# A change to a kernel

A Trainium2 kernel in Tile. Each change is traced through the code before it is run; then its result is given, and at the end why.

## The inputs

From the reference program:

~~~python
D_MODEL = 2048
BATCH = 1
SEQ = 256
DEPTH = 2
MIX_WIDTH = 2048
CONV_WIDTH = 1024
CONV_KERNEL = 31
MOBA_HEADS = 8
MOBA_HEAD_DIM = 128
MOBA_WIDTH = MOBA_HEADS * MOBA_HEAD_DIM
MOBA_BLOCK = 256
MOBA_TOPK = 3
MOBA_QCHUNK = 32
EVEN_IN = 3 * CONV_WIDTH + 4 * MOBA_WIDTH
DSA_HEADS = 16
DSA_HEAD_DIM = 128
DSA_WIDTH = DSA_HEADS * DSA_HEAD_DIM
Q_LORA = 512
KV_LORA = 256
IDX_HEADS = 16
IDX_DIM = 64
DSA_TOPK_MAX = 256
DSA_QCHUNK = 128
ODD_IN = Q_LORA + KV_LORA + IDX_DIM + IDX_HEADS + DSA_WIDTH
N_EVEN = (DEPTH + 1) // 2
N_ODD = DEPTH // 2
EPS = 1e-6
DEPTH_2 = 1
N_DN_HEADS = 8
DN_HEAD_DIM = 128
DN_WIDTH = N_DN_HEADS * DN_HEAD_DIM
N_FOURIER_GROUPS = 8
FOURIER_GROUP_DIM = 128
FOURIER_WIDTH = N_FOURIER_GROUPS * FOURIER_GROUP_DIM
CONV_WIDTH_2 = 5
CHUNK = 64
D_FF = 4 * D_MODEL
N_BRANCHES = 2
SPLIT_SIZES = (DN_WIDTH, DN_WIDTH, DN_WIDTH, DN_WIDTH, FOURIER_WIDTH, 4 * N_DN_HEADS, N_BRANCHES * D_MODEL)
IN_WIDTH = int(sum(SPLIT_SIZES))
def setup_inputs(seed=0):
    out = dict(first_inputs(seed))
    for name, value in second_inputs(seed + 1).items():
        if name != "x":
            out[name + "_2"] = value
    return out
def setup_inputs(seed=0):
    import zlib
    import numpy as np
    out = dict(_drawn_inputs(seed))
    spreads = {}
    factors = {'even_norm': 7.755,
     'even_b_glu': 8.0,
     'even_b_dw': 6.25,
     'even_conv_ln_g': 8.0,
     'even_conv_ln_b': 8.0,
     'even_b_pw': 7.255,
     'odd_norm': 4.294,
     'odd_q_norm': 5.846,
     'odd_kv_norm': 8.0,
     'odd_ik_ln_g': 5.805,
     'odd_ik_ln_b': 6.809,
     'g_mix_2': 4.341,
     'g_dn_head_2': 22.498,
     'g_mlp_2': 12.021,
     'g_final_2': 8.425}
    for name, (base, spread) in spreads.items():
        noise = np.random.default_rng([zlib.crc32(name.encode()), seed]).standard_normal(out[name].shape)
        drawn = base * np.exp(spread * noise) if base else spread * noise
        out[name] = jnp.asarray(drawn.astype(out[name].dtype))
    for name, factor in factors.items():
        out[name] = (out[name] * factor).astype(out[name].dtype)
    return out
~~~

## The kernel

This version passes the check below. Parts that the changes do not touch are left out, as marked.

~~~python
import math
from functools import partial
from contextlib import ExitStack
import numpy as np
import concourse.bass as bass
import concourse.tile as tile
from concourse import mybir
from concourse._compat import with_exitstack
F32 = mybir.dt.float32
F32R = mybir.dt.float32r
BF16 = mybir.dt.bfloat16
AF = mybir.ActivationFunctionType
ALU = mybir.AluOpType
AX = mybir.AxisListType
PSUM = bass.MemoryType.PSUM
P = 128
T = 256
D = 2048
EPS = 1e-6
EPS2 = 128 * EPS * EPS
NEG = -1e30
GONE = -3e38
RK, RB = 2, 5
WK, WB = 2, 3
PACE = 1.4
DB = 7
PACE2 = 0.57
Y1, Y2 = 8, 8
ORD = ((0, 1, 2, 3), (4, 5, 6, 7, 8, 9))
COLS = [
# ... lines 31 to 34 left out
COL_AT = {}
# ... lines 36 to 39 left out
NCOLS = _n
@with_exitstack
def body(ctx: ExitStack, tc: tile.TileContext, I, out, stop=None, dbg=None):
    nc = tc.nc
    cst = ctx.enter_context(tc.tile_pool(name="cst", bufs=1))
    wp = ctx.enter_context(tc.tile_pool(name="wp", bufs=3))
    act = ctx.enter_context(tc.tile_pool(name="act", bufs=4))
    tmp = ctx.enter_context(tc.tile_pool(name="tmp", bufs=2))
    pan = ctx.enter_context(tc.tile_pool(name="pan", bufs=2, space=PSUM))
    pms = ctx.enter_context(tc.tile_pool(name="pms", bufs=4, space=PSUM))
    g0 = cst.tile([P, 16], F32, name="g0")
    with tc.high_priority():
        nc.sync.dma_start(g0, I["cols"][:, 0:16])
    cols = cst.tile([P, NCOLS], F32, name="cols")
    nc.gpsimd.dma_start(cols, I["cols"])
    kons = cst.tile([P, 128 + 384], F32, name="kons")
# ... lines 56 to 58 left out
    ones = cst.tile([P, P], F32, name="ones")
    nc.vector.memset(ones, 1.0)
    eps = cst.tile([P, 1], F32, name="eps")
    nc.vector.memset(eps, EPS)
    eps2 = cst.tile([P, 1], F32, name="eps2")
    nc.vector.memset(eps2, EPS2)
    def col(name, j, n=1):
        o, _ = COL_AT[name]
        return cols[:, o + j : o + j + n]
    blk = ExitStack()
    b1 = blk.enter_context(tc.tile_pool(name="b1", bufs=1))
    xres = b1.tile([P, 2, D], F32, name="xres")
    def ms(name, tag="ms"):
        return pms.tile([P, 512], F32, name=name, tag=tag, bufs=2)
    def mb(name):
        return ms(name, "mb")
    def ps_panel(name):
        return pan.tile([P, 2, 512], F32, name=name, tag="pan")
    aside, due = [], [0.0]
    def split_w(raw, nk, ncol, name):
        with tc.high_priority():
            hi = wp.tile([P, WK, 512], F32R, name=f"wh_{name}", tag="wh", bufs=WB)
            lo = wp.tile([P, WK, 512], F32R, name=f"wl_{name}", tag="wl", bufs=WB)
# ... lines 82 to 94 left out
    behind, paid = [], [0.0]
    def run_behind(us=None):
        paid[0] += us or 0
        while behind and (us is None or paid[0] > 0):
            try:
                paid[0] -= next(behind[0])
            except StopIteration:
                behind.pop(0)
        if not behind:
            paid[0] = 0.0
    def finish_aside():
        while aside:
            aside.pop(0)()
    uid = [0]
    here = [b1]
    def gemm(W, c0, ncol, kts, xs, mode, ps, before=None):
        n = len(kts)
        at = 0
        rk = 2 if before else RK
        for s in range(0, n, rk):
            grp = kts[s : s + rk]
            uid[0] += 1
            if before and s % 4 == 0:
                before(s // 4)
            with tc.high_priority():
                raw = wp.tile([P, RK, 512], F32, name=f"wr_{uid[0]}", tag="wr", bufs=RB)
                nc.sync.dma_start(
                    raw[:, : len(grp), :ncol],
                    W[grp[0] * P : (grp[-1] + 1) * P, c0 : c0 + ncol].rearrange(
                        "(k p) c -> p k c", p=P
                    ),
                )
            for u in range(0, len(grp), WK):
                sub = grp[u : u + WK]
                wh, wl = split_w(raw[:, u : u + len(sub), :ncol], len(sub), ncol, f"{uid[0]}_{u}")
                for k, kt in enumerate(sub):
                    xh, xl = xs(kt)
                    first, last = at == 0, at == n - 1
                    at += 1
                    if mode == "A":
                        for tt in range(2):
                            o = ps[:, tt, :ncol]
                            t0, t1 = tt * P, (tt + 1) * P
                            nc.tensor.matmul(o, xh[:, t0:t1], wh[:, k, :], start=first, stop=False)
                            nc.tensor.matmul(o, xh[:, t0:t1], wl[:, k, :], start=False, stop=False)
                            nc.tensor.matmul(o, xl[:, t0:t1], wh[:, k, :], start=False, stop=last)
                    else:
                        for j in range((ncol + P - 1) // P):
                            m = min(P, ncol - j * P)
                            o = ps[:m, j // 2, (j % 2) * T : (j % 2 + 1) * T]
                            c = slice(j * P, j * P + m)
                            st = first and j % 2 == 0
                            nc.tensor.matmul(o, wh[:, k, c], xh, start=st, stop=False, skip_group_check=True)
                            nc.tensor.matmul(o, wh[:, k, c], xl, start=False, stop=False, skip_group_check=True)
                            nc.tensor.matmul(o, wl[:, k, c], xh, start=False, stop=last, skip_group_check=True)
    def panel_pair(name, dt=F32R, tag="x"):
        h = act.tile([P, 4, T], dt, name=f"{name}h", tag=f"{tag}h")
        l = act.tile([P, 4, T], dt, name=f"{name}l", tag=f"{tag}l")
        return h, l
    def lookup(pairs):
        return lambda kt: (pairs[kt // 4][0][:, kt % 4, :], pairs[kt // 4][1][:, kt % 4, :])
    def split(hi, lo, src):
        nc.scalar.copy(hi, src)
        nc.vector.tensor_sub(lo, src, hi.bitcast(F32))
    def rsqrt_of(o, ss, n, add=EPS):
        uid[0] += 1
        w = ss.shape[1]
        pool = here[0] if w > 2 else tmp
        a = pool.tile([P, w], F32, name=f"rs_{uid[0]}", tag=f"rs{w}", bufs=1 if w > 2 else 2)
        nc.scalar.activation(o, ss, AF.Abs_reciprocal_sqrt, scale=1.0 / n, bias=eps if add == EPS else eps2)
        nc.vector.scalar_tensor_tensor(a, ss, n * add, o, ALU.add, ALU.mult)
        nc.vector.scalar_tensor_tensor(a, a, -0.5 / n, o, ALU.mult, ALU.mult)
        nc.vector.scalar_tensor_tensor(o, a, 1.5, o, ALU.add, ALU.mult)
    def row_bcast(r, name):
        rb = cst.tile([P, 512], F32, name=name, tag="rbc", bufs=2)
        ps = ms(f"{name}_ps")
        for tt in range(2):
            dg = tmp.tile([P, P], F32, name=f"{name}_dg{tt}", tag="dg")
            nc.vector.tensor_scalar(dg, ident, r[:, tt : tt + 1], None, op0=ALU.mult)
            nc.tensor.matmul(ps[:, tt * P : (tt + 1) * P], ones, dg, start=True, stop=True)
        nc.scalar.copy(rb[:, 0:T], ps[:, 0:T])
        nc.scalar.copy(rb[:, T : 2 * T], ps[:, 0:T])
        return rb
    def mul_rows(o, ps, rb):
        with tc.high_priority():
            nc.vector.tensor_tensor(
                o.rearrange("p (a b) t -> p a (b t)", a=2), ps, rb[:, None, :].to_broadcast([P, 2, 512]), op=ALU.mult
            )
# ... lines 183 to 199 left out
    def attend(name, qT, kT, v0, v1, bias, scale):
# ... lines 201 to 203 left out
        S = b1.tile([P, 384], F32, name=f"{name}_S", tag="att_s", bufs=2)
        nc.vector.tensor_add(S, s[:, 0:384], bias)
        m = b1.tile([P, 8], F32, name=f"{name}_m", tag="att_m", bufs=2)
        cut = (slice(0, 128), slice(128, 384))
        for tt in range(2):
            nc.vector.tensor_reduce(m[:, tt : tt + 1], S[:, cut[tt]], AX.X, ALU.max)
        nc.vector.tensor_scalar(m[:, 2:4], m[:, 0:2], -scale, None, op0=ALU.mult)
        for tt in range(2):
# ... lines 212 to 216 left out
        for tt in range(2):
# ... lines 218 to 221 left out
        PT = b1.tile([P, 384], F32, name=f"{name}_PT", tag="att_p", bufs=2)
# ... lines 223 to 227 left out
    def out_proj(W, kts, xs, name, gain, res, old=None):
        old = old or (lambda tt, p: res[:, tt, p * 512 : (p + 1) * 512])
        ss = cst.tile([P, 2, 4], F32, name=f"{name}_ss", tag="ss", bufs=2)
        pairs = []
        for p in range(4):
# ... lines 233 to 235 left out
            for tt in range(2):
                nc.vector.tensor_add(res[:, tt, c], ps[:, tt, :], old(tt, p))
                sq = tmp.tile([P, 512], BF16, name=f"{name}_sq{p}{tt}", tag="sq")
# ... lines 239 to 243 left out
    def rstd_of(ss, name, n=D):
        t = cst.tile([P, 2], F32, name=f"{name}_sum", tag="rsum", bufs=2)
        r = cst.tile([P, 2], F32, name=f"{name}_r", tag=f"{name}_r")
        nc.vector.tensor_reduce(t, ss, AX.X, ALU.add)
        rsqrt_of(r, t, n)
        return r
    def done(name, srcs):
        if stop == name:
            for o, s in srcs:
                nc.sync.dma_start(o, s)
            return True
        return False
    start = ExitStack()
    e0 = start.enter_context(tc.tile_pool(name="ev0", bufs=1))
    xp = []
    acc = e0.tile([P, 4, T], F32, name="sumsq")
    def load_x(p):
        raw = e0.tile([P, 4, T], F32, name=f"xraw{p}", tag="xraw", bufs=4)
        pr = panel_pair(f"x0_{p}")
# ... lines 263 to 273 left out
        else:
            sq = e0.tile([P, 4, T], F32, name=f"xsq{p}", tag="xsq", bufs=2)
# ... lines 276 to 281 left out
    ps = ms("ev_ss")
    for j in range(4):
        nc.tensor.matmul(ps[:, 0:T], ones, acc[:, j, :], start=j == 0, stop=j == 3)
    rb = cst.tile([P, 512], F32, name="ev_rb", tag="rbc", bufs=2)
    rsqrt_of(rb[:, 0:T], ps[:, 0:T], D)
    nc.scalar.copy(rb[:, T : 2 * T], rb[:, 0:T])
    rt = cst.tile([P, 2], F32, name="ev_rt")
    ps = ms("ev_rt_ps")
    for tt in range(2):
        nc.tensor.transpose(ps[:, tt * P : (tt + 1) * P], rb[:, tt * P : (tt + 1) * P], ident)
    for tt in range(2):
        nc.scalar.copy(rt[:, tt : tt + 1], ps[:, tt * P : tt * P + 1])
    start.close()
    with tc.tile_pool(name="ev", bufs=2) as ev:
        W = I["even_w_in"]
        u, cacc = [], []
        def tap(o, i, w):
            nc.vector.scalar_tensor_tensor(o, i, col("w_dw", w), o, ALU.mult, ALU.add)
        for p in range(2):
# ... lines 301 to 303 left out
            uv = ev.tile([P, 4, T], F32, name=f"u{p}", tag="u")
# ... lines 305 to 307 left out
            sg = ev.tile([P, 4, T], F32, name=f"sg{p}", tag="sg", bufs=1)
# ... lines 309 to 316 left out
            ca = ev.tile([P, 4, T], F32, name=f"ca{p}", tag="ca")
# ... lines 318 to 327 left out
        for lst, c0, nm in ((q, 3072, "q"), (k, 4096, "k")):
            for p in range(2):
                ps = ps_panel(f"e{nm}{p}")
                gemm(W, c0 + p * 512, 512, K16, xs, "B", ps)
                t = ev.tile([P, 4, T], F32, name=f"e{nm}_{p}", tag=f"e{nm}")
                mul_rows(t, ps, rb)
                lst.append(t)
        for p in range(2):
            ps = ps_panel(f"ev{p}")
            gemm(W, 5120 + p * 512, 512, K16, xs, "A", ps)
            t = ev.tile([P, 2, 512], F32, name=f"ev_{p}", tag="evv")
# ... lines 339 to 341 left out
        for tt in range(2):
# ... lines 343 to 350 left out
        for p in range(2):
            ps = ps_panel(f"agate{p}")
            gemm(W, 2048 + p * 512, 512, K16, xs, "B", ps)
            t = ev.tile([P, 4, T], F32, name=f"ag_{p}", tag="ag")
# ... lines 355 to 361 left out
        mu = ev.tile([P, T], F32, name="ln_mu_sb", tag="mu", bufs=1)
# ... lines 363 to 370 left out
        rl = ev.tile([P, T], F32, name="ln_r", tag="mu", bufs=1)
        rsqrt_of(rl, vps[:, 0:T], 1024)
        cp = []
        for p in range(2):
# ... lines 375 to 380 left out
            ch = ev.tile([P, 4, T], F32R, name=f"ch{p}", tag="ek")
            cl = ev.tile([P, 4, T], F32R, name=f"cl{p}", tag="u")
# ... lines 383 to 385 left out
        for p in range(2):
            ps = ps_panel(f"bgate{p}")
            gemm(W, 6144 + p * 512, 512, K16, xs, "B", ps)
            t = ev.tile([P, 4, T], F32, name=f"bg_{p}", tag="sg", bufs=1)
# ... lines 390 to 394 left out
        cs = lookup(cp)
# ... lines 396 to 410 left out
    rt = rstd_of(ss, "odd")
    rb = row_bcast(rt, "od_rb")
    with tc.tile_pool(name="od", bufs=2) as od:
        W = I["odd_w_in"]
        ps = ps_panel("cq")
        gemm(W, 0, 512, K16, xs, "A", ps)
        st = od.tile([P, 24], F32, name="od_st", tag="st", bufs=1)
        def rms_scale(ps, c0, n, at):
            for tt in range(2):
                sq = tmp.tile([P, 512], BF16, name=f"lsq{at}{tt}", tag="sq")
                nc.scalar.activation(
                    sq[:, :n], ps[:, tt, c0 : c0 + n], AF.Square, scale=rt[:, tt : tt + 1],
                    accum_out=st[:, at + tt : at + tt + 1],
                )
            rsqrt_of(st[:, at + 2 : at + 4], st[:, at : at + 2], n)
            nc.vector.tensor_mul(st[:, at + 2 : at + 4], st[:, at + 2 : at + 4], rt)
            return st[:, at + 2 : at + 4]
        r = rms_scale(ps, 0, 512, 0)
        lat = od.tile([P, 2, 512], F32, name="cqn", tag="ok")
        for tt in range(2):
            nc.vector.tensor_scalar(lat[:, tt, :], ps[:, tt, :], r[:, tt : tt + 1], None, op0=ALU.mult)
        cqp = (od.tile([P, 4, T], F32R, name="cqh", tag="cqh", bufs=1),
               od.tile([P, 4, T], F32R, name="cql", tag="cql", bufs=1))
        transposed_pair(cqp, [lat[:, 0, :], lat[:, 1, :]], lambda kt: col("q_norm", kt), 0, 4)
        ps = ps_panel("ckv")
        gemm(W, 512, 336, K16, xs, "A", ps)
        r = rms_scale(ps, 0, 256, 4)
        lat2 = od.tile([P, 2, 384], F32, name="ckvn", tag="ov")
        for tt in range(2):
            nc.vector.tensor_scalar(lat2[:, tt, 0:256], ps[:, tt, 0:256], r[:, tt : tt + 1], None, op0=ALU.mult)
        kvp = (od.tile([P, 2, T], F32R, name="kvh", tag="kvh", bufs=1),
               od.tile([P, 2, T], F32R, name="kvl", tag="kvl", bufs=1))
        iw = od.tile([P, 2, 16], F32, name="iw", tag="iw", bufs=1)
        for tt in range(2):
            nc.vector.tensor_scalar(
                iw[:, tt, :], ps[:, tt, 320:336], rt[:, tt : tt + 1], 16 ** -0.5 * 64 ** -0.5, op0=ALU.mult, op1=ALU.mult
            )
            a = lat2[:, tt, 256:320]
            nc.scalar.activation(
                a, ps[:, tt, 256:320], AF.Copy, scale=rt[:, tt : tt + 1], accum_out=st[:, 8 + tt : 9 + tt]
            )
        nc.vector.tensor_scalar(st[:, 10:12], st[:, 8:10], 1.0 / 64, None, op0=ALU.mult)
        for tt in range(2):
            a = lat2[:, tt, 256:320]
            nc.vector.tensor_scalar(a, a, st[:, 10 + tt : 11 + tt], None, op0=ALU.subtract)
            nc.scalar.activation(lat2[:, tt, 320:384], a, AF.Square, accum_out=st[:, 12 + tt : 13 + tt])
        rsqrt_of(st[:, 14:16], st[:, 12:14], 64)
        for tt in range(2):
# ... lines 459 to 461 left out
        transposed_pair(kvp, [lat2[:, 0, :], lat2[:, 1, :]], lambda kt: col("kv_norm", kt), 0, 2)
        ips = ms("ikT_ps")
        for tt in range(2):
            nc.tensor.transpose(ips[:, tt * P : (tt + 1) * P], lat2[:, tt, 256:384], ident)
        ikT = od.tile([P, T], F32, name="ikT", tag="ikT", bufs=1)
        nc.scalar.activation(ikT, ips[:, 0:T], AF.Identity, scale=col("ik_g", 0), bias=col("ik_b", 0))
        cqs = lambda kt: (cqp[0][:, kt, :], cqp[1][:, kt, :])
        kvs = lambda kt: (kvp[0][:, kt, :], kvp[1][:, kt, :])
        iq = []
        for p in range(2):
            ps = ps_panel(f"iq{p}")
            gemm(I["odd_w_iq"], p * 512, 512, [0, 1, 2, 3], cqs, "B", ps)
            t = od.tile([P, 4, T], F32, name=f"iq_{p}", tag="oq")
            nc.scalar.copy(t.rearrange("p (a b) t -> p a (b t)", a=2), ps)
            iq.append(t)
        sc = od.tile([P, 384], F32, name="sc", tag="sc", bufs=1)
        for h in range(16):
            t = iq[h // 8][:, (h % 8) // 2, :]
            b = (h % 2) * 64
            ps = (ms if h % 2 else mb)(f"ix{h}")
            nc.tensor.matmul(ps[:, 0:128], t[b : b + 64, 0:128], ikT[b : b + 64, 0:128], start=True, stop=True)
            nc.tensor.matmul(ps[:, 128:384], t[b : b + 64, 128:256], ikT[b : b + 64, :], start=True, stop=True)
            rl = b1.tile([P, 384], F32, name=f"rl{h}", tag="att_s", bufs=2)
            nc.scalar.activation(rl, ps[:, 0:384], AF.Relu)
            prev = cmask if h == 0 else sc
            for tt, c in ((0, slice(0, 128)), (1, slice(128, 384))):
                nc.vector.scalar_tensor_tensor(
                    sc[:, c], rl[:, c], iw[:, tt, h : h + 1], prev[:, c], ALU.mult, ALU.add
                )
        m8 = od.tile([P, 2, 8], F32, name="m8", tag="m8", bufs=1)
        for _ in range(8):
            for tt, c in ((0, slice(0, 128)), (1, slice(128, 384))):
                nc.vector.max(out=m8[:, tt, :], in_=sc[:, c])
                nc.vector.match_replace(out=sc[:, c], in_to_replace=m8[:, tt, :], in_values=sc[:, c], imm_value=GONE)
# ... lines 496 to 498 left out
        for p in range(4):
            ps = ps_panel(f"og{p}")
            gemm(W, 848 + p * 512, 512, K16, xs, "B", ps)
            t = od.tile([P, 4, T], F32, name=f"og_{p}", tag="sg", bufs=4)
            mul_rows(t, ps, rb)
            nc.scalar.activation(t, t, AF.Silu)
            sg.append(t)
        yp = []
        for p in range(4):
            ps = ps_panel(f"oq{p}")
            gemm(I["odd_w_qb"], p * 512, 512, [0, 1, 2, 3], cqs, "B", ps)
            q = od.tile([P, 4, T], F32, name=f"oq_{p}", tag="oq")
            nc.scalar.copy(q.rearrange("p (a b) t -> p a (b t)", a=2), ps)
            ps = ps_panel(f"ok{p}")
            gemm(I["uk"], p * 512, 512, [0, 1], kvs, "B", ps)
            k = od.tile([P, 4, T], F32, name=f"ok_{p}", tag="ok")
            nc.scalar.copy(k.rearrange("p (a b) t -> p a (b t)", a=2), ps)
            ps = ps_panel(f"ov{p}")
            gemm(I["uv"], p * 512, 512, [0, 1], kvs, "A", ps)
            v = od.tile([P, 2, 512], F32, name=f"ov_{p}", tag="ov")
            nc.scalar.copy(v, ps)
            pr = panel_pair(f"y1_{p}", tag="y")
            for j in range(4):
                o = attend(
# ... lines 523 to 525 left out
                nc.vector.tensor_mul(sg[p][:, j, :], o, sg[p][:, j, :])
                split(pr[0][:, j, :], pr[1][:, j, :], sg[p][:, j, :])
            yp.append(pr)
    mid = blk.enter_context(tc.tile_pool(name="mid", bufs=1))
    fnb = mid.tile([P, D], F32, name="fnb")
    nc.gpsimd.dma_start(fnb, I["final_norm"].partition_broadcast(P))
    fgm = cst.tile([P, 16], F32, name="fgm")
    nc.vector.tensor_mul(fgm, col("final_norm", 0, 16), col("g_mix", 0, 16))
    xp, ss = out_proj(I["odd_w_out"], K16, lookup(yp), "oo", lambda kt: fgm[:, kt : kt + 1], xres)
    if done("x2", [(out[tt * P : (tt + 1) * P, :], xres[:, tt, :]) for tt in range(2)]):
        blk.close()
        return
    dr = ctx.enter_context(tc.tile_pool(name="dr", bufs=1, space=bass.MemoryType.DRAM))
    x2d = dr.tile([P, 2, D], F32, name="x2d")
    rf = rstd_of(ss, "fin1")
    ss = cst.tile([P, 2, 4], F32, name="x2_ss", tag="ss", bufs=2)
    for p in range(4):
        c = slice(p * 512, (p + 1) * 512)
        for tt in range(2):
            nc.vector.scalar_tensor_tensor(xres[:, tt, c], xres[:, tt, c], rf[:, tt : tt + 1], fnb[:, c], ALU.mult, ALU.mult)
            sq = tmp.tile([P, 512], BF16, name=f"x2_sq{p}{tt}", tag="sq")
            nc.scalar.activation(sq, xres[:, tt, c], AF.Square, accum_out=ss[:, tt, p : p + 1])
        nc.gpsimd.dma_start(x2d[:, :, c], xres[:, :, c])
    r2 = rstd_of(ss, "mix")
    rt = cst.tile([P, 2], F32, name="b2_rt")
    nc.vector.tensor_mul(rt, rf, r2)
    rb = row_bcast(rt, "b2_rb")
    blk.close()
    xs = lookup(xp)
    gated = dr.tile([8, P, 4, T], F32, name="gated")
    zd = dr.tile([2, P, 4, T], F32, name="zd")
    with tc.tile_pool(name="b2", bufs=1) as b2:
        here[0] = b2
        W = I["w_in_2"]
        k2 = b2.tile([P, 896], F32, name="k2")
        nc.gpsimd.dma_start(k2, I["kons2"][:, 0:896])
        tri = [k2[:, 0:384], k2[:, 384:768]]
        lv = [k2[:, 768:832], k2[:, 832:896]]
        k2r = b2.tile([P, 6, P], F32R, name="k2r")
        stage = b2.tile([P, 512], F32, name="k2_in", tag="ef", bufs=2)
        nc.gpsimd.dma_start(stage, I["kons2"][:, 896:1408])
        nc.scalar.copy(k2r[:, 0:4, :].rearrange("p a c -> p (a c)"), stage)
        nc.scalar.copy(k2r[:, 4, :], ones)
        nc.scalar.copy(k2r[:, 5, :], ident)
        strict, after = [k2r[:, 0, :], k2r[:, 1, :]], [k2r[:, 2, :], k2r[:, 3, :]]
        ones_r, ident_r = k2r[:, 4, :], k2r[:, 5, :]
        B, GS = 32, P * P + P
        scr = [dr.tile([16 * GS], F32, name=f"scr{i}") for i in range(3)]
        as_mats = lambda t: t.rearrange("(g e) -> g e", e=GS)[:, 0 : P * P].rearrange("g (p c) -> p g c", c=P)
        as_blocks = lambda t: t.rearrange("(n e) -> n e", e=GS // 4)[:, 0 : B * P].rearrange("n (j c) -> n j c", c=P)[:, :, 0:B]
        zero = b2.tile([P, 4, T], F32, name="zero", tag="pre", bufs=2).rearrange("p a t -> p (a t)")
        nc.gpsimd.memset(zero, 0.0)
        for t in scr[1:]:
            for c0 in range(0, 16 * GS // P, 688):
                nc.gpsimd.dma_start(t.rearrange("(p c) -> p c", p=P)[:, c0 : c0 + 688], zero[:, 0:688])
        adt = b2.tile([P, 32], F32, name="adt")
        nc.gpsimd.dma_start(adt, I["adt"].partition_broadcast(P))
        lnb = b2.tile([P, 2, 16], F32, name="lnb")
        dech = b2.tile([P, 2, 16], F32R, name="dech")
        decl = b2.tile([P, 2, 16], F32, name="decl")
        def ef(name, shape=(P, 512)):
            return b2.tile(list(shape), F32, name=name, tag="ef", bufs=2)
        def de(name, shape=(P, 512)):
            return b2.tile(list(shape), F32, name=name, tag="de", bufs=4)
        def dslot(name, dt=F32):
            return b2.tile([P, 4, T], dt, name=name, tag="d", bufs=DB)
        def projected(c0, name):
            ps = ps_panel(name)
            gemm(W, c0, 512, K16, xs, "B", ps)
            pre = b2.tile([P, 4, T], F32, name=f"{name}_pre", tag="pre", bufs=2)
            mul_rows(pre, ps, rb)
            return pre
        def convolved(c0, ft0, name):
            pre = projected(c0, name)
            cv = dslot(f"{name}_cv")
            for j in range(4):
                nc.scalar.activation(cv[:, j, :], pre[:, j, :], AF.Copy, scale=col("conv_w", (ft0 + j) * 5 + 2))
            for s in (0, 1, 3, 4):
                o = s - 2
                a, b = max(0, -o), T - max(0, o)
                for j in range(4):
                    nc.vector.scalar_tensor_tensor(
                        cv[:, j, a:b], pre[:, j, a + o : b + o], col("conv_w", (ft0 + j) * 5 + s), cv[:, j, a:b],
                        ALU.mult, ALU.add,
                    )
            nc.scalar.activation(cv, cv, AF.Silu)
            return cv
        def decays():
            ps = ps_panel("scal")
            gemm(W, 5120, 32, K16, xs, "B", ps)
            sc = ef("scal_sb", (32, T))
            nc.vector.tensor_tensor(sc, ps[:32, 0, 0:T], rb[:32, 0:T], op=ALU.mult)
            tp = ms("scal_tp")
            for tt in range(2):
                nc.tensor.transpose(tp[:, tt * 32 : (tt + 1) * 32], sc[:, tt * P : (tt + 1) * P], ident[:32, :32])
            v = tp[:, 0:64].rearrange("p (t c) -> p t c", t=2)
            w = b2.tile([P, 6, 2, 32], F32, name="soft")
            a, e, u, l, c, m = (w[:, i] for i in range(6))
            nc.vector.tensor_scalar(a[:, :, 0:16], v[:, :, 0:16], -1.0, None, op0=ALU.mult)
            nc.vector.tensor_tensor(a[:, :, 16:32], v[:, :, 16:32], adt[:, None, 16:32].to_broadcast([P, 2, 16]), op=ALU.add)
            nc.scalar.activation(e, a, AF.Abs)
            nc.scalar.activation(e, e, AF.Exp, scale=-1.0)
            nc.vector.tensor_scalar(u, e, 1.0, None, op0=ALU.add)
            nc.scalar.activation(l, u, AF.Ln)
            nc.vector.tensor_scalar(c, u, -1.0, None, op0=ALU.add)
            nc.vector.tensor_tensor(c, e, c, op=ALU.subtract)
            nc.vector.reciprocal(m, u)
            nc.vector.tensor_mul(c, c, m)
# ... lines 634 to 636 left out
            ea = b2.tile([P, 16], F32, name="ealog")
# ... lines 638 to 640 left out
            )
            split(dech, decl, c[:, :, 0:16])
        def delta(hf, q, k, v):
            n = f"d{hf}"
            yt = lambda name, tag: act.tile([P, 4, T], F32, name=name, tag=tag)
            ksq = yt(f"{n}_ksq", "yh")
            nc.scalar.activation(ksq, k, AF.Square)
            ps = mb(f"{n}_kss")
            for h in range(4):
                for tt in range(2):
                    nc.tensor.matmul(
                        ps[:, 4 * tt + h : 4 * tt + h + 1], ksq[:, h, tt * P : (tt + 1) * P], ones[:, 0:1],
                        start=True, stop=True,
                    )
            yield 1.0
            kn = b2.tile([P, 4, 8], F32, name=f"{n}_kn", tag="kn", bufs=2)
# ... lines 657 to 665 left out
            V = dslot(f"{n}_V").rearrange("p a (b c) -> p (a b c)", b=2).rearrange("p (t f) -> p t f", t=2)
            for tt in range(2):
                ps = mb(f"{n}_vt{tt}")
                for h in range(4):
                    nc.tensor.transpose(ps[:, h * P : (h + 1) * P], v[:, h, tt * P : (tt + 1) * P], ident)
                for h in range(4):
                    c = slice(h * P, (h + 1) * P)
                    nc.scalar.activation(V[:, tt, c], ps[:, c], AF.Copy, scale=w[:, 4 * tt + h : 4 * tt + h + 1])
                yield 1.0
            Rd = [b2.tile([P, 4, 384], F32, name=f"{n}_R{d}", tag="R", bufs=2) for d in range(2)]
            Aw = [b2.tile([P, 4, 384], F32, name=f"{n}_A{d}", tag="A", bufs=2) for d in range(2)]
            diag = [Rd[0][:, :, 128:384], Rd[1][:, :, 0:256]]
            diag = [t.rearrange("p h (u c) -> p h u c", u=2) for t in diag]
            off = [Rd[0][:, :, 0:128], Rd[1][:, :, 256:384]]
            cuts = ((slice(0, 256), slice(256, 384)), (slice(0, 128), slice(128, 384)))
            for h in range(4):
                G = de(f"{n}_G{h}")
                H = de(f"{n}_H{h}")
                for t, o in ((k, G), (q, H)):
                    ps = ms(f"{n}_gh{h}{o is H}")
                    for i, (jt, it) in enumerate(((0, 1), (0, 0), (1, 1), (1, 0))):
                        nc.tensor.matmul(
                            ps[:, i * P : (i + 1) * P], k[:, h, jt * P : (jt + 1) * P], t[:, h, it * P : (it + 1) * P],
                            start=True, stop=True,
                        )
                    for jt in range(2):
                        c = slice(jt * T, (jt + 1) * T)
                        nc.scalar.activation(o[:, c], ps[:, c], AF.Copy, scale=s_[:, 4 * jt + h : 4 * jt + h + 1])
                    yield 0.6
                for d in range(2):
                    hd = d * 8 + 4 * hf + h
                    cut = cuts[d]
                    gm = []
                    for w in (dech.bitcast(F32), decl):
                        g = b2.tile([P, 384], F32R, name=f"{n}_gm{h}{d}{len(gm)}", tag="gm", bufs=3)
                        for tt in range(2):
                            nc.scalar.activation(g[:, cut[tt]], tri[d][:, cut[tt]], AF.Copy, scale=w[:, tt, hd : hd + 1])
                        gm.append(g)
                        yield 0.5
                    ps = mb(f"{n}_D{h}{d}")
                    far, at, dg = (
                        (slice(256, 384), slice(0, 128), slice(128, 384)) if d == 0
                        else (slice(0, 128), slice(256, 384), slice(0, 256))
                    )
                    for g in gm:
                        nc.tensor.matmul(ps[:, 0:384], strict[d], g, start=g is gm[0], stop=False, skip_group_check=True)
                    for g in gm:
                        nc.tensor.matmul(ps[:, at], ones_r, g[:, far], start=False, stop=False, skip_group_check=True)
                    nc.tensor.matmul(
                        ps[:, dg].rearrange("p (u c) -> p u c", u=2), ident_r, after[d][:, None, :].to_broadcast([P, 2, P]),
                        start=False, stop=True, skip_group_check=True,
                    )
                    F = de(f"{n}_F{h}{d}", (P, 384))
                    for tt in range(2):
                        nc.scalar.activation(F[:, cut[tt]], ps[:, cut[tt]], AF.Exp, bias=lnb[:, tt, hd : hd + 1])
                    c = slice(d * P, d * P + 384)
                    nc.vector.tensor_mul(Rd[d][:, h, :], F, G[:, c])
                    nc.vector.tensor_mul(Aw[d][:, h, :], F, H[:, c])
                    yield 0.7
            o = dslot(f"{n}_o")
            nc.scalar.activation(o, q, AF.Square, scale=(P * EPS) ** 0.5)
            yield 1.0
            mats = [as_mats(t) for t in scr]
            for d in range(2):
                for u in range(2):
                    nc.gpsimd.dma_start(mats[0][:, d * 8 + u : (d + 1) * 8 : 2, :], diag[d][:, :, u, :])
            flat = lambda t: t.rearrange("p a t -> p (a t)")
            N, S, U = flat(yt(f"{n}_N", "yh")), flat(yt(f"{n}_S", "yl")), flat(yt(f"{n}_U", "yh"))
# ... lines 734 to 741 left out
            for c in range(B - 1, 0, -1):
# ... lines 743 to 745 left out
                )
                nc.vector.tensor_tensor(S3[:, 0:c, c:B], S3[:, 0:c, c:B], U3[:, 0:c, c:B], op=ALU.subtract)
                yield 2 * (c * (B - c) / 960 + 0.06)
            nc.vector.tensor_copy(U3, S3.rearrange("p j i -> p i j"))
            for t, lo, hi in ((scr[1], S, U), (scr[2], U, S)):
                nc.gpsimd.dma_start(as_blocks(t)[0:32], sq3(lo, 0, 32))
                nc.gpsimd.dma_start(as_blocks(t)[32:64], sq3(hi, 32, 64))
            yield 1.1
            X, Tr = [], []
            for d in range(2):
                for lst, m, tag in ((X, mats[1], "yh"), (Tr, mats[2], "yl")):
                    t = flat(yt(f"{n}_{tag}{d}", tag)).rearrange("p (g c) -> p g c", c=P)
                    nc.gpsimd.dma_start(t, m[:, d * 8 : (d + 1) * 8, :])
                    lst.append(t)
            yield Y2
            four = lambda t: t.rearrange("p (g c) -> p g c", c=P)
            eight = lambda t: t.rearrange("p (g c) -> p g c", c=64)
            pairs_ = lambda t: t.rearrange("p g (w x c) -> p g w x c", w=2, x=2)
            for d in range(2):
                R8 = lambda g: diag[d][:, g // 2, g % 2, :]
                x = d
                zp = mb(f"{n}_z{d}")
                for g in range(8):
                    nc.tensor.matmul(
                        eight(zp)[:, g, :], R8(g), pairs_(Tr[d])[:, g, :, x, :], start=True, stop=True
                    )
                Z = flat(yt(f"{n}_Z{d}", "yl")).rearrange("p (g c) -> p g c", c=P)
                nc.gpsimd.memset(pairs_(Z)[:, :, :, 1 - x, :], 0.0)
                nc.vector.tensor_tensor(
                    pairs_(Z)[:, :, :, x, :], eight(zp).rearrange("p g (w c) -> p g w c", w=2),
                    lv[d].rearrange("p (w c) -> p w c", w=2)[:, None, :, :].to_broadcast([P, 8, 2, 32]), op=ALU.mult,
                )
                yield 1.0
                xp_ = mb(f"{n}_xz{d}")
                for g in range(8):
                    nc.tensor.matmul(
                        eight(xp_)[:, g, :], Z[:, g, :], pairs_(X[d])[:, g, :, 1 - x, :], start=True, stop=True
                    )
                s, a0 = slice(64 * d, 64 * d + 64), (0, 96)[d]
                tp_ = mb(f"{n}_tz{d}")
                t8 = tp_[:, 0:256].rearrange("p (g c) -> p g c", c=32)
                for g in range(8):
                    nc.tensor.matmul(
                        t8[s, g, :], X[d][s, g, s], Z[s, g, a0 : a0 + 32], start=True, stop=True
                    )
                nc.vector.tensor_tensor(Tr[d][s, :, a0 : a0 + 32], Tr[d][s, :, a0 : a0 + 32], t8[s], op=ALU.subtract)
                v4 = pairs_(X[d])[:, :, :, 1 - x, :]
                nc.vector.tensor_tensor(v4, v4, eight(xp_).rearrange("p g (w c) -> p g w c", w=2), op=ALU.subtract)
                yield 1.0
                r = slice(64 * (1 - d), 64 * (1 - d) + 64)
                zp = mb(f"{n}_z2{d}")
                for g in range(8):
                    nc.tensor.matmul(
                        eight(zp)[r, g, :], R8(g)[s, r], Tr[d][s, g, s], start=True, stop=True
                    )
                Z2 = flat(yt(f"{n}_Y{d}", "yl")).rearrange("p (g c) -> p g c", c=P)
                nc.scalar.copy(Z2[r, :, 0:64], eight(zp)[r])
                yield 0.5
                xp_ = mb(f"{n}_x2{d}")
                for g in range(8):
                    nc.tensor.matmul(
                        eight(xp_)[s, g, :], Z2[r, g, 0:64], X[d][r, g, r], start=True, stop=True
                    )
                nc.vector.tensor_tensor(X[d][s, :, r], X[d][s, :, r], eight(xp_)[s], op=ALU.subtract)
                yield 0.6
            Ws = []
            for d in range(2):
                ws = [None, None]
                for step in range(2):
                    tt = step if d == 0 else 1 - step
                    src = V[:, tt, :]
                    if step:
                        yp_ = mb(f"{n}_y{d}")
                        for h in range(4):
                            nc.tensor.matmul(
                                four(yp_)[:, h, :], off[d][:, h, :], four(ws[1 - tt])[:, h, :], start=True, stop=True
                            )
                        src = ef(f"{n}_v{d}")
                        nc.vector.tensor_tensor(src, V[:, tt, :], yp_, op=ALU.subtract)
                        yield 0.6
                    wp_ = mb(f"{n}_w{d}{tt}")
                    for h in range(4):
                        nc.tensor.matmul(
                            four(wp_)[:, h, :], X[d][:, 2 * h + tt, :], src[:, h * P : (h + 1) * P], start=True, stop=True
                        )
                    ws[tt] = de(f"{n}_W{d}{tt}")
                    nc.scalar.copy(ws[tt], wp_)
                    yield 0.5
                Ws.append(ws)
            for a in range(2):
                ps = mb(f"{n}_O{a}")
                for e in range(2):
                    h = 2 * a + e
# ... lines 839 to 847 left out
                    )
                    for i, (d, tt, dst, rhs) in enumerate(jobs):
                        nc.tensor.matmul(
                            dst, Ws[d][tt][:, h * P : (h + 1) * P], rhs, start=e == 0 and i == 0, stop=i == 5,
                            skip_group_check=True,
                        )
                sq = ef(f"{n}_osq{a}")
                nc.scalar.activation(sq, ps, AF.Square, scale=P ** -0.5)
                yield 0.6
                sp = mb(f"{n}_oss{a}")
                nc.tensor.matmul(sp, ones, sq, start=True, stop=False)
                nc.tensor.matmul(
                    sp, ones, o[:, 2 * a : 2 * a + 2, :].rearrange("p a t -> p (a t)"), start=False, stop=True
                )
                r = ef(f"{n}_or{a}")
                rsqrt_of(r, sp, 1, EPS2)
                nc.vector.scalar_tensor_tensor(
                    o[:, 2 * a : 2 * a + 2, :].rearrange("p a t -> p (a t)"), ps, col("g_head", 0), r, ALU.mult, ALU.mult
                )
                yield 2.6
            os_.append(o)
        def gate(p):
            g = projected(5152 + p * 512, f"g{p}")
            nc.scalar.activation(g, g, AF.Sigmoid)
            nc.gpsimd.dma_start(gated[p], g)
        def zgate(p):
            z = projected(3072 + p * 512, f"z{p}")
            nc.scalar.activation(z, z, AF.Silu)
            nc.gpsimd.dma_start(zd[p], z)
        os_ = []
        for hf in range(2):
            q = convolved(hf * 512, 4 * hf, f"q{hf}")
            k = convolved(1024 + hf * 512, 8 + 4 * hf, f"k{hf}")
            v = convolved(2048 + hf * 512, 16 + 4 * hf, f"v{hf}")
            if hf == 0:
                decays()
            behind.append(delta(hf, q, k, v))
            for p in ORD[hf]:
                (gate if p < 8 else lambda p: zgate(p - 8))(p)
        run_behind()
        dft = b2.tile([P, 1024], F32, name="dft", tag="A", bufs=2)
        nc.gpsimd.dma_start(dft, I["dft"][:, 0:1024])
        dft = dft.rearrange("p (t s c) -> p t s c", t=2, s=2)
        cs = ef("dft_d", (P, 256))
        nc.gpsimd.dma_start(cs, I["dft"][:, 1024:1280])
        frp, opp = [], []
        for p in range(2):
            ps = ps_panel(f"f{p}")
            gemm(W, 4096 + p * 512, 512, K16, xs, "B", ps)
            f = b2.tile([P, 4, T], F32, name=f"f{p}_sb", tag="pre", bufs=2)
            nc.scalar.copy(f.rearrange("p (a b) t -> p a (b t)", a=2), ps)
            pr = (dslot(f"fr{p}h", F32R), dslot(f"fr{p}l", F32R))
            for g in range(4):
                xc = ms(f"xc{p}{g}")
                X2 = ef(f"X2{p}{g}")
                for tt in range(2):
                    nc.tensor.matmul(
                        xc[:, tt * T : (tt + 1) * T], f[:, g, tt * P : (tt + 1) * P], cs, start=True, stop=True
                    )
                    nc.scalar.activation(
                        X2[:, tt * T : (tt + 1) * T], xc[:, tt * T : (tt + 1) * T], AF.Copy, scale=rt[:, tt : tt + 1]
                    )
                fo = ms(f"fo{p}{g}")
                for i, (tt, s) in enumerate(((0, 0), (0, 1), (1, 0), (1, 1))):
                    nc.tensor.matmul(
                        fo[:, 0:T], X2[:, tt * T + s * P : tt * T + (s + 1) * P], dft[:, tt, s, :], start=i == 0, stop=i == 3
                    )
                split(pr[0][:, g, :], pr[1][:, g, :], fo[:, 0:T])
            frp.append(pr)
        for p in range(2):
            z = b2.tile([P, 4, T], F32, name=f"z{p}_back", tag="pre", bufs=2)
            nc.sync.dma_start(z, zd[p])
            nc.vector.tensor_mul(os_[p], os_[p], z)
            pr = panel_pair(f"op{p}")
            split(*pr, os_[p])
            opp.append(pr)
        yp = []
        for p in range(4):
            t = []
            for i, (w, pairs, nm) in enumerate((("w_dn_up_2", opp, "a"), ("w_fourier_2", frp, "f"))):
                ps = ps_panel(f"y{nm}{p}")
                gemm(I[w], p * 512, 512, list(range(8)), lookup(pairs), "B", ps)
                g = b2.tile([P, 4, T], F32, name=f"gb{nm}{p}", tag="pre", bufs=2)
                nc.sync.dma_start(g, gated[4 * i + p])
                nc.vector.tensor_tensor(
                    g.rearrange("p (a b) t -> p a (b t)", a=2), ps, g.rearrange("p (a b) t -> p a (b t)", a=2), op=ALU.mult
                )
                t.append(g)
            nc.vector.tensor_add(t[0], t[0], t[1])
            pr = panel_pair(f"y2_{p}", tag="y")
            split(*pr, t[0])
            yp.append(pr)
        if stop == "mix":
            return
    mp = ctx.enter_context(tc.tile_pool(name="mp", bufs=1))
    xres = mp.tile([P, 2, D], F32, name="xres2")
    def old_x(tt, p):
        if tt == 0:
            old_x.t = mp.tile([P, 2, 512], F32, name=f"x2_{p}", tag="x2", bufs=2)
            nc.sync.dma_start(old_x.t, x2d[:, :, p * 512 : (p + 1) * 512])
        return old_x.t[:, tt, :]
    xp, ss = out_proj(I["w_o_2"], K16, lookup(yp), "wo", lambda kt: col("g_mlp", kt), xres, old_x)
    if done("x3", [(out[tt * P : (tt + 1) * P, :], xres[:, tt, :]) for tt in range(2)]):
        return
    xs = lookup(xp)
    rm = rstd_of(ss, "mlp")
    rm2 = cst.tile([P, 2], F32, name="rm2")
    nc.vector.tensor_mul(rm2, rm, rm)
    def up(g, p):
        n = f"u{g}{p}"
        ps = ps_panel(n)
        gemm(I["w_mlp_up_2"], (4 * g + p) * 512, 512, K16, xs, "B", ps)
        r = mp.tile([P, 4, T], F32, name=f"{n}_r", tag="relu", bufs=2)
        nc.scalar.activation(r.rearrange("p (a b) t -> p a (b t)", a=2), ps, AF.Relu)
        nc.vector.tensor_mul(r, r, r)
        if g % 2 == 0:
            pr = panel_pair(n, tag="y")
        else:
            pr = (mp.tile([P, 4, T], F32R, name=f"{n}h", tag="hh", bufs=4),
                  mp.tile([P, 4, T], F32R, name=f"{n}l", tag="hl", bufs=4))
        split(*pr, r)
        return pr
    fs = cst.tile([P, 2, 4], F32, name="fs", tag="ss", bufs=2)
    def down(g, p, hs):
        ps = ps_panel(f"dn{g}{p}")
        base = 16 * g
        gemm(I["w_mlp_down_2"], p * 512, 512, [base + i for i in range(16)], lambda kt: hs(kt - base), "A", ps)
        c = slice(p * 512, (p + 1) * 512)
        for tt in range(2):
            nc.vector.scalar_tensor_tensor(
                xres[:, tt, c], ps[:, tt, :], rm2[:, tt : tt + 1], xres[:, tt, c], ALU.mult, ALU.add
            )
            if g == 3:
                sq = tmp.tile([P, 512], BF16, name=f"fsq{p}{tt}", tag="sq")
                nc.scalar.activation(sq, xres[:, tt, c], AF.Square, accum_out=fs[:, tt, p : p + 1])
    cur = [up(0, p) for p in range(4)]
    for g in range(4):
        nxt = []
        for p in range(4):
            if g < 3:
                nxt.append(up(g + 1, p))
            down(g, p, lookup(cur))
        cur = nxt
    r = rstd_of(fs, "last")
    for p in range(4):
        c = slice(p * 512, (p + 1) * 512)
        gb = mp.tile([P, 512], F32, name=f"gf_bc{p}", tag="gf", bufs=4)
        nc.gpsimd.dma_start(gb, I["g_final"][c].partition_broadcast(P))
        for tt in range(2):
            nc.vector.scalar_tensor_tensor(xres[:, tt, c], xres[:, tt, c], r[:, tt : tt + 1], gb, ALU.mult, ALU.mult)
            nc.sync.dma_start(out[tt * P : (tt + 1) * P, c], xres[:, tt, c])
def _consts():
# ... lines 1000 to 1018 left out
    angd = 2 * np.pi * (np.outer(d, d) % P) / P
    dft = np.concatenate([ct[0], st[0], ct[1], st[1], np.cos(angd), np.sin(angd)], axis=1)
    return {k: np.ascontiguousarray(v, dtype=np.float32) for k, v in (("kons", kons), ("kons2", kons2), ("dft", dft))}
def layouts(inp):
    a = {k: np.asarray(v) for k, v in inp.items()}
# ... lines 1024 to 1048 left out
    d.update(_consts())
    return d
def kernel(**inputs):
    import concourse.bacc as bacc
    from concourse.bass_utils import run_bass_kernel_spmd
    arrays = layouts(inputs)
    nc = bacc.Bacc("TRN2", target_bir_lowering=False, num_devices=1)
    aps = {
        k: nc.dram_tensor(f"in_{k}", v.shape, mybir.dt.from_np(v.dtype), kind="ExternalInput").ap()
        for k, v in arrays.items()
    }
    out = nc.dram_tensor("out_0", (1, T, D), F32, kind="ExternalOutput").ap()
    with tile.TileContext(nc) as tc:
        body(tc, aps, out[0])
    r = run_bass_kernel_spmd(nc, [{f"in_{k}": v for k, v in arrays.items()}], core_ids=[0])
    return r.results[0]["out_0"]
~~~

## The check

Each version is built for the chip and then run in the instruction-level simulator with its race detector on. The run must end, and the outputs must be finite and agree with the reference within bounds. A version can fail by a data race, a semaphore race, a deadlock, NaN or inf, wrong values, a read of memory that it has not written, or a refusal by the build. The simulator fills memory that was never written with NaN and refuses most reads of bytes that still belong to an earlier tile. Tile gives a tile its slot at its first write; tiles of one tag take their slots in the order in which the code first writes them, while other ready work may be reordered; a deadlock over slots is found when the kernel is built.

## Change 1, to the kernel above

~~~diff
--- before.py
+++ after.py
@@ -583,8 +583,8 @@
         lnb = b2.tile([P, 2, 16], F32, name="lnb")
         dech = b2.tile([P, 2, 16], F32R, name="dech")
         decl = b2.tile([P, 2, 16], F32, name="decl")
-        def ef(name, shape=(P, 512)):
-            return b2.tile(list(shape), F32, name=name, tag="ef", bufs=2)
+        def ef(name, shape=(P, 512), dt=F32):
+            return b2.tile(list(shape), dt, name=name, tag="ef", bufs=2)
         def de(name, shape=(P, 512)):
             return b2.tile(list(shape), F32, name=name, tag="de", bufs=4)
         def dslot(name, dt=F32):
@@ -884,38 +884,49 @@
             behind.append(delta(hf, q, k, v))
             for p in ORD[hf]:
                 (gate if p < 8 else lambda p: zgate(p - 8))(p)
-        run_behind()
-        dft = b2.tile([P, 1024], F32, name="dft", tag="A", bufs=2)
-        nc.gpsimd.dma_start(dft, I["dft"][:, 0:1024])
-        dft = dft.rearrange("p (t s c) -> p t s c", t=2, s=2)
-        cs = ef("dft_d", (P, 256))
-        nc.gpsimd.dma_start(cs, I["dft"][:, 1024:1280])
-        frp, opp = [], []
+        def thrice(o, a, b, start, stop):
+            nc.tensor.matmul(o, a[0], b[0], start=start, stop=False)
+            nc.tensor.matmul(o, a[0], b[1], start=False, stop=False)
+            nc.tensor.matmul(o, a[1], b[0], start=False, stop=stop)
+        def fourier(p, f):
+            pr = (dslot(f"fr{p}h", F32R), dslot(f"fr{p}l", F32R))
+            for g in range(4):
+                xc = ms(f"xc{p}{g}")
+                X2 = [ef(f"X2{p}{g}{i}", dt=F32R) for i in range(2)]
+                for tt in range(2):
+                    c = slice(tt * T, (tt + 1) * T)
+                    thrice(xc[:, c], [t[:, g, tt * P : (tt + 1) * P] for t in f], dft[1], True, True)
+                    r = rt[:, tt : tt + 1]
+                    nc.scalar.activation(X2[0][:, c], xc[:, c], AF.Copy, scale=r)
+                    nc.vector.scalar_tensor_tensor(X2[1][:, c], xc[:, c], r, X2[0][:, c].bitcast(F32), ALU.mult, ALU.subtract)
+                fo = mb(f"fo{p}{g}")
+                for i in range(4):
+                    c = slice(i * P, (i + 1) * P)
+                    thrice(
+                        fo[:, 0:T], [t[:, c] for t in X2], [t[:, i * T : (i + 1) * T] for t in dft[0]], i == 0, i == 3
+                    )
+                split(pr[0][:, g, :], pr[1][:, g, :], fo[:, 0:T])
+            frp.append(pr)
+        fs, frp, opp = [], [], []
         for p in range(2):
             ps = ps_panel(f"f{p}")
             gemm(W, 4096 + p * 512, 512, K16, xs, "B", ps)
-            f = b2.tile([P, 4, T], F32, name=f"f{p}_sb", tag="pre", bufs=2)
-            nc.scalar.copy(f.rearrange("p (a b) t -> p a (b t)", a=2), ps)
-            pr = (dslot(f"fr{p}h", F32R), dslot(f"fr{p}l", F32R))
-            for g in range(4):
-                xc = ms(f"xc{p}{g}")
-                X2 = ef(f"X2{p}{g}")
-                for tt in range(2):
-                    nc.tensor.matmul(
-                        xc[:, tt * T : (tt + 1) * T], f[:, g, tt * P : (tt + 1) * P], cs, start=True, stop=True
-                    )
-                    nc.scalar.activation(
-                        X2[:, tt * T : (tt + 1) * T], xc[:, tt * T : (tt + 1) * T], AF.Copy, scale=rt[:, tt : tt + 1]
-                    )
-                fo = ms(f"fo{p}{g}")
-                for i, (tt, s) in enumerate(((0, 0), (0, 1), (1, 0), (1, 1))):
-                    nc.tensor.matmul(
-                        fo[:, 0:T], X2[:, tt * T + s * P : tt * T + (s + 1) * P], dft[:, tt, s, :], start=i == 0, stop=i == 3
-                    )
-                split(pr[0][:, g, :], pr[1][:, g, :], fo[:, 0:T])
-            frp.append(pr)
+            f = [b2.tile([P, 4, T], F32R, name=f"f{p}_{i}", tag=("R", "pre")[p], bufs=2) for i in range(2)]
+            a, b = (t.rearrange("p (a b) t -> p a (b t)", a=2) for t in f)
+            split(a, b, ps)
+            fs.append(f)
+        run_behind()
+        dft = []
+        for nm, tag, b, c in (("t", "A", 2, slice(0, 1024)), ("d", "gm", 3, slice(1024, 1280))):
+            n = c.stop - c.start
+            src = b2.tile([P, n], F32, name=f"dft_{nm}", tag="pre", bufs=2)
+            nc.gpsimd.dma_start(src, I["dft"][:, c])
+            pr = [b2.tile([P, n], F32R, name=f"dft_{nm}{i}", tag=tag, bufs=b) for i in range(2)]
+            split(*pr, src)
+            dft.append(pr)
+        fourier(0, fs[0])
         for p in range(2):
-            z = b2.tile([P, 4, T], F32, name=f"z{p}_back", tag="pre", bufs=2)
+            z = act.tile([P, 4, T], F32, name=f"z{p}_back", tag="yh")
             nc.sync.dma_start(z, zd[p])
             nc.vector.tensor_mul(os_[p], os_[p], z)
             pr = panel_pair(f"op{p}")
@@ -927,6 +938,8 @@
             for i, (w, pairs, nm) in enumerate((("w_dn_up_2", opp, "a"), ("w_fourier_2", frp, "f"))):
                 ps = ps_panel(f"y{nm}{p}")
                 gemm(I[w], p * 512, 512, list(range(8)), lookup(pairs), "B", ps)
+                if (p, i) == (0, 0):
+                    fourier(1, fs[1])
                 g = b2.tile([P, 4, T], F32, name=f"gb{nm}{p}", tag="pre", bufs=2)
                 nc.sync.dma_start(g, gated[4 * i + p])
                 nc.vector.tensor_tensor(
~~~

### Trace

1. The hunks in order.
 - `ef` gains `dt=F32`: tag "ef", 2 slots, now also F32R tiles.
 - `run_behind()` moves from before the Fourier projections to after them. The old `dft` (tag "A"), `cs` (tag "ef") and inline Fourier loop go.
 - New `thrice`: three F32R matmuls per product.
 - New `fourier(p, f)`: `xc` in tag "ms", `X2` as two F32R "ef" tiles, `fo` moved to tag "mb", results in `dslot`.
 - The projection loop keeps `f` as a hi/lo pair, tag "R" for p=0 and "pre" for p=1, `bufs=2`.
 - The DFT table loads go through `src` in tag "pre" and are split into "A" pairs (1024 wide) and "gm" pairs (256 wide).
 - `fourier(0, fs[0])` precedes the `z` loop; `z` moves to `act` tag "yh".
 - `fourier(1, fs[1])` is called inside the `(p, i) == (0, 0)` iteration, before that iteration's `gb` tile in "pre".

2. `ef` with `dt`. A `[P, 512]` F32R tile has 2048 bytes per partition, as its F32 predecessor did. Each `g` in `fourier` takes exactly two "ef" tiles, X20 and X21. Both are read by the `fo` matmuls of the same `g`, and neither write needs a later `g`. The next `g` waits for those matmuls, so two slots suffice.

3. `thrice` and its start flags. For `xc`, tt=0 starts on columns 0:256 and tt=1 starts on columns 256:512 of the same bank. Does the second start spoil the first? By the Trainium skill's PSUM page, a start clears written bits over the bank and leaves data. The tt=0 group has already issued its third matmul, and nothing accumulates into it afterwards. The reads of `xc[:, 0:256]` see intact data. For `fo`, start is given only on i=0's first matmul, and the other eleven add. This closes.

4. Index check in `fourier`. The old left operand was `X2[:, tt*T + s*P : ...]` with (tt, s) over (0,0),(0,1),(1,0),(1,1), giving offsets 0, 128, 256, 384. The new `i * P` gives the same. The old `dft[:, tt, s, :]` in a (2, 2, 256) layout has offsets 0, 256, 512, 768, and the new `i * T` agrees. `X2[1] = xc*r - X2[0]` is the residue of the scaled value. The dropped lo*lo term is the same omission as in `gemm`. The arithmetic holds.

5. Operand legality. `split(a, b, ps)` has `a`, `b` and `ps` all shaped `[P, 2, 512]`. ScalarE and VectorE read PSUM and write SBUF, and the vector subtraction takes only one PSUM tensor. `scalar_tensor_tensor` for X21 likewise takes one PSUM tensor, one `[P, 1]` scalar and one SBUF tensor. Each new F32R operand is produced by a scalar copy, an activation or a vector operation. No refusal follows from these lines.

6. Sizes in borrowed tags. "R" and "A" slots hold 4*384*4 = 6144 bytes; `f0_i` and `dft_ti` need 4096. A "gm" slot holds 384*4 = 1536 bytes; `dft_di` needs 1024. `z` is the same `[P, 4, T]` F32 as other "yh" users. No slot grows.

7. Tag "R" for p=0. `f0_0` and `f0_1` are written by `split(a, b, ps)` before `run_behind()` drains the second `delta`. If `d1_R0` and `d1_R1` were already written, the two `f0` tiles wait for their last readers, the `off[d]` matmuls, which the code may emit later. Those matmuls do not read `f0`, so other ready work could pass the blocked split; the two "pan" slots hold `f0` and `f1` meanwhile, and the printed `delta` takes "ms" and "mb", not "pan". How far `delta` has advanced depends on the pacing in the omitted lines of `split_w`, so this place stays open and does not decide anything by itself.

8. Tag "pre" for p=1. Earlier users are `zero` and `projected`'s tiles, last the "pre" tile of zgate(1) (ORD[1] ends with 8, 9). Their readers are the Silu/Sigmoid, the DMA and the convolutions, so both slots come free. Then, in code order:
 - `f1_0`, first written by `nc.scalar.copy(hi, src)` in `split(a, b, ps)`, takes one "pre" slot.
 - `f1_1`, first written by the `tensor_sub`, takes the other.
 - `src` named `dft_t`, first written by `nc.gpsimd.dma_start(src, I["dft"][:, c])`, is the third tile of a tag with `bufs=2`.

9. Is a slot released before `dft_t` needs it? `fs.append(f)` keeps the pair. The only readers of `f1_0` and `f1_1`, apart from the split's own read of hi, are in `fourier(1, fs[1])`: `thrice(xc[:, c], [t[:, g, tt * P : (tt + 1) * P] for t in f], dft[1], True, True)`. There `a[0]` is `f1_0` and `a[1]` is `f1_1`, through g=3, tt=1. Both slots stay held until the last of those matmuls.

10. What do those matmuls need? They read `dft[1]`, the "gm" pair made by `split(*pr, src)` from `dft_d`, itself a "pre" tile written after `dft_t`. So:
 - the DMA into `dft_t` waits for the release of `f1_0`;
 - the release of `f1_0` waits for the `xc1*` matmuls of `fourier(1)`;
 - those matmuls wait for `dft_d0` and `dft_d1`, hence for the DMA into `dft_d`;
 - the DMA into `dft_d` needs a "pre" slot as well, and `dft_d` cannot take one ahead of `dft_t`.
 This is a closed ring.

11. Could reordering open it? Same-tag first writes keep code order, so `dft_t` and `dft_d` cannot take slots ahead of `f1_0` and `f1_1`. The f1 splits depend only on the "f1" panel gemm, and `fourier(1)` cannot issue without `dft[1]`. No pacing value and no omitted line alters the count of four "pre" tiles over two slots. The old code avoided this: its table went to "A" and "ef", and each `f` was consumed in its own iteration.

12. Remaining places. `z` in "yh" (4 slots) follows `delta`'s tiles, whose uses are emitted by `run_behind()`; each `z` is read only by one `tensor_mul`, so it releases. `fourier(1)` fills `frp[1]` before the first `w_fourier_2` gemm at (0, 1), so `lookup(frp)` is complete. The name `fs` is rebound later to the `cst` tile, after its list use ends.

13. Weighing. The "R" tag ordering is a possible obstacle. The "pre" ring is certain on every schedule and is met when slots are assigned, before anything is simulated. The forecast is a deadlock over slots: `dft_t` waits for `f1_0`, whose last reader waits for the table staged through "pre".

Verdict before the run: it deadlocks (chance of passing: 2 in 100).

### Result

The version deadlocked.

~~~text
DeadlockException: Deadlock detected!
Tile dft_t_13879 (needed by I-13880, InstDMACopy from kernel.py::923) is waiting for a slot of tag 'pre' of pool 'b2' (bufs=2); all of that tag's slots are held by f1_0_13850, f1_1_13851.
Tile wh_443_0_14350 (needed by I-14352, InstTensorCopy from kernel.py::83) is waiting for a slot of tag 'wh' of pool 'wp' (bufs=3); all of that tag's slots are held by wh_440_0_14260, wh_441_0_14290, wh_442_0_14320.
Tile wr_448_14511 (needed by I-14512, InstDMACopy from kernel.py::121) is waiting for a slot of tag 'wr' of pool 'wp' (bufs=5); all of that tag's slots are held by wr_443_14348, wr_444_14387, wr_445_14417, wr_446_14447, wr_447_14477.
If the tiles on a line above must be live at the same time, raise bufs= for their tag or give some of them another tag.
  line 1074, in kernel: with tile.TileContext(nc) as tc:
~~~

## Trying a fix

Step 10 found this: `dft_t` waits for tag "pre", whose two slots are held by `f1_0` and `f1_1`. The "wh" and "wr" lines likely follow from it. A repair must stage both tables outside "pre"; "yh" has four slots of 4096 bytes and `run_behind()` ends its `delta` uses.

~~~diff
--- before.py
+++ after.py
@@ -920,5 +920,5 @@
         for nm, tag, b, c in (("t", "A", 2, slice(0, 1024)), ("d", "gm", 3, slice(1024, 1280))):
             n = c.stop - c.start
-            src = b2.tile([P, n], F32, name=f"dft_{nm}", tag="pre", bufs=2)
+            src = act.tile([P, n], F32, name=f"dft_{nm}", tag="yh")
             nc.gpsimd.dma_start(src, I["dft"][:, c])
             pr = [b2.tile([P, n], F32R, name=f"dft_{nm}{i}", tag=tag, bufs=b) for i in range(2)]
~~~

Each `src` is read only by its `split`, so its "yh" slot comes free before the `z` and `y2` tiles need it, and "pre" holds only `f1_0` and `f1_1` until `fourier(1)` ends. The wider table needs 4096 bytes, exactly the slot, so no space is added. The "d" tag holds at most six live tiles of seven. The remaining risk is the order over "R", but the message lists no wait there. Chance of passing: 88 in 100.

The patched version passed the check.

The run confirms that moving the staging alone breaks the ring; nothing was run on a chip. The patch cures the fault and keeps the whole change, at the price that `src` now shares "yh" with `z` and the `y2` panels. "at most six live tiles of seven" counts only `os_` and the two `fr` pairs; it leaves out the tiles that `convolved` and `delta` hold in tag "d" before the end of `delta`. That a repair "must stage both tables outside" tag "pre" was too strict: a third "pre" slot would also break this ring, since each staging tile is released by its own `split`, and so would another tag for an `f1` tile, if there is room. The message names both ways.

## Why change 1 failed

A tile that waits for a slot must not supply, even through other tiles, the work that frees that slot. The rule follows from the check's text: a slot is given at the first write, and one tag is served in code order. Before the change, the last reader of each `f` needed no table staged in "pre", so the tag's two slots always came free.

The patch cures the fault for the check.

On a chip. The build stops while the instructions are being ordered, so no program exists and nothing reaches a chip.

The trace in hindsight. The forecast was right. Steps 8 to 10 decided it, and step 11's count of four tiles (`f1_0`, `f1_1`, `dft_t`, `dft_d`) over two slots holds.

Step 7 rested on the pacing in left-out lines and left "R" open. The patched version still puts `f0_0` and `f0_1` in "R" and passes, so that order closes no ring in this build. The trace did not count tag "d".

To carry over. When a change keeps tiles live across a later load, and stages that load in the same tag, compare the tag's `bufs` with those tiles plus the staging tile, and check whether their last readers need the staged data. Repeat the check for any tag the staging is moved to.
